# A change to a kernel

A Trainium2 kernel in Tile. Each change is traced through the code before it is run; then its result is given, and at the end why.

## The inputs

From the reference program:

~~~python
D_MODEL = 1024
BATCH = 1
SEQ = 1024
DEPTH = 1
D_MIX = D_MODEL
POOL_WIDTH = D_MIX // 4
POOL_WINDOWS = (2, 4, 8, 16)
N_POOL_GROUPS = len(POOL_WINDOWS)
POOL_GROUP_DIM = POOL_WIDTH // N_POOL_GROUPS
SSD_WIDTH = D_MIX - POOL_WIDTH
SSD_HEAD_DIM = 64
SSD_HEADS = SSD_WIDTH // SSD_HEAD_DIM
SSD_GROUPS = 4
SSD_HEADS_PER_GROUP = SSD_HEADS // SSD_GROUPS
SSD_STATE = 128
SSD_CONV = 4
SSD_CHUNK = 128
SSD_CONV_DIM = SSD_WIDTH + 2 * SSD_GROUPS * SSD_STATE
IN_PROJ_DIM = POOL_WIDTH + SSD_WIDTH + SSD_CONV_DIM + SSD_HEADS
N_EXPERT_GROUPS = 4
EXPERTS_PER_GROUP = 8
N_EXPERTS = N_EXPERT_GROUPS * EXPERTS_PER_GROUP
TOP_K = 2
EXPERT_FF = 512
MOE_BLOCK = 128
NORM_EPS = 1e-6
N_MIXERS = 4
HEAD_DIM = 64
N_Q_HEADS = D_MODEL // HEAD_DIM
N_KV_HEADS = 4
GQA_GROUP = N_Q_HEADS // N_KV_HEADS
ATTN_Q_DIM = N_Q_HEADS * HEAD_DIM
ATTN_KV_DIM = N_KV_HEADS * HEAD_DIM
ATTN_IN_DIM = ATTN_Q_DIM + 2 * ATTN_KV_DIM
SWA_WINDOW = 128
SWA_BLOCK = 128
MOBA_BLOCK = 256
def setup_inputs(seed=0):
    out = dict(first_inputs(seed))
    for name, value in second_inputs(seed + 1).items():
        if name != "x":
            out[name + "_2"] = value
    return out
def setup_inputs(seed=0):
    import zlib
    import numpy as np
    out = dict(_drawn_inputs(seed))
    spreads = {}
    factors = {'b_group': 6.06,
     'b_router': 4.984,
     'norm_mix_2': 5.799,
     'norm_ffn_2': 4.076,
     'swa_sinks_2': 31.464}
    for name, (base, spread) in spreads.items():
        noise = np.random.default_rng([zlib.crc32(name.encode()), seed]).standard_normal(out[name].shape)
        drawn = base * np.exp(spread * noise) if base else spread * noise
        out[name] = __import__('jax').numpy.asarray(drawn.astype(out[name].dtype))
    for name, factor in factors.items():
        out[name] = (out[name] * factor).astype(out[name].dtype)
    return out
~~~

## The kernel

This version passes the check below. Parts that the changes do not touch are left out, as marked.

~~~python
from collections import deque
from contextlib import ExitStack
import numpy as _np
import concourse.bacc as _bacc
import concourse.bass as bass
import concourse.tile as _tile
from concourse import mybir
from concourse.masks import make_identity
F32 = mybir.dt.float32
F32R = mybir.dt.float32r
BF16 = mybir.dt.bfloat16
I32 = mybir.dt.int32
# ... lines 13 to 20 left out
P = 128
# ... lines 22 to 26 left out
        self.k, self.slots, self.tiles = k, slots, {}
# ... lines 28 to 34 left out
class _K:
    def __init__(self, es, nc, tc, I, out, dump=None, stop=99):
        self.nc, self.tc, self.I, self.out = nc, tc, I, out
# ... lines 38 to 41 left out
        self.slab = ent(tc.tile_pool(name="slab", bufs=1))
# ... lines 43 to 45 left out
    def S(self, i, shape=(P, 1024), dt=F32):
        return self.slab.tile(list(shape), dt, name=f"s{i}")
# ... lines 48 to 54 left out
        return self.small.tile(list(shape), dt, name=name, bufs=1)
    def bank(self, tag, shape=(P, 512), dt=F32):
        return self.psum.tile(list(shape), dt, name=tag)
    def acc(self, shape=(P, 512)):
        t = self.bank(f"a{self.acc_i % 3}", shape)
        self.acc_i += 1
        return t
    def constants(self):
        nc, I = self.nc, self.I
        cr = self.S(31, [8, P])
        nc.sync.dma_start(cr, I["c"].rearrange("a (b p) -> (a b) p", p=P))
        self.ident = self.C("ident", [P, P])
        make_identity(nc, self.ident)
        pc = self.bank("t0")
        nc.tensor.transpose(pc[:, :8], cr, self.ident[:8, :8])
        self.cs = self.C("cs", [P, 8])
        nc.scalar.activation(self.cs, pc[:, :8], AF.Silu)
        self.ones = self.C("ones", [P, P])
        nc.vector.memset(self.ones, 1.0)
        self.mhalf = self.C("mhalf", [P, 1])
        nc.vector.memset(self.mhalf, -0.5)
        jp = self.S(13, [P, P], I32)
        nc.gpsimd.iota(jp, pattern=[[1, P]], base=0, channel_multiplier=-1)
        self.tri = self.C("tri", [P, P])
        nc.vector.tensor_scalar(self.tri, jp, 0.0, None, op0=ALU.is_ge)
        st = self.S(11, [P, P])
        st2 = self.S(12, [P, P])
        rows = lambda name, n: I[name].flatten_outer_dims().rearrange("a (b p) -> (a b) p", p=P) \
            if len(I[name].shape) > 1 else I[name].rearrange("(b p) -> b p", p=P)
        q = []
        self.vecs = {}
        r = 0
        for name, n in (("b_ada", 48), ("conv_w", 56), ("conv_b", 14)):
            q.append((st[r:r + n], rows(name, n)))
            self.vecs[name] = (0, r)
            r += n
        n1 = r
        r = 0
        for name, n in (("ssd_norm_w", 6), ("pool_scale", 2), ("final_norm_w", 8),
                        ("norm_mix_2", 8), ("norm_ffn_2", 8)):
            q.append((st2[r:r + n], rows(name, n)))
            self.vecs[name] = (1, r)
            r += n
        n2 = r
        self.vec_rows = (st, n1, st2, n2)
        self.dtb = self.C("dtb", [P, 12])
        self.sel = self.C("sel", [P, 12])
        nc.vector.tensor_reduce(self.sel, self.ident.rearrange("p (g c) -> p c g", g=4)[:, 0:12], axis=AX.X, op=ALU.add)
        self.wdt = self.S(22, [P, KC, 32])
        nc.gpsimd.memset(self.wdt, 0.0)
        self.sums, self.rr = self.C("sums", [P, 8, 2]), self.C("rr", [P, 8])
        self.alog = self.C("alog", [P, 12])
        self.dsk = self.C("dsk", [P, 6])
        self.br = self.C("br", [P, 36])
        self.sink = self.C("sink", [P, 16])
        q.append((self.wdt[:, :, 0:12], I["w_in"].rearrange("a (k p) n -> (a p) k n", p=P)[:, :, 2816:2828]))
        q.append((self.dtb, _view(I["dt_bias"], 0, [[0, P], [1, 12]])))
        q.append((self.alog, _view(I["a_log"], 0, [[0, P], [1, 12]])))
        for h in range(2):
            q.append((self.dsk[64 * h:64 * h + 64], _view(I["d_skip"], h, [[0, 64], [2, 6]])))
        q.append((self.br[:, 0:4], _view(I["b_group"], 0, [[0, P], [1, 4]])))
        q.append((self.br[:, 4:36], _view(I["b_router"], 0, [[0, P], [1, 32]])))
        q.append((self.sink, _view(I["swa_sinks_2"], 0, [[0, P], [1, 16]])))
        self.little = q
    def vec_cols(self):
        nc = self.nc
        st, n1, st2, n2 = self.vec_rows
        pv = self.bank("t0")
        nc.tensor.transpose(pv[:, :n1], st[:n1], self.ident[:n1, :n1])
        nc.tensor.transpose(pv[:, 128:128 + n2], st2[:n2], self.ident[:n2, :n2])
        self.vc = self.C("vc", [P, 160])
        nc.vector.tensor_copy(self.vc[:, :n1], pv[:, :n1])
        nc.vector.tensor_copy(self.vc[:, 128:128 + n2], pv[:, 128:128 + n2])
        one = self.vcol("b_ada", 8, 8)
        nc.vector.tensor_scalar(one, one, 1.0, None, op0=ALU.add)
    def vcol(self, name, j, n=1):
        b, r = self.vecs[name]
        o = 128 * b + r + j
        return self.vc[:, o:o + n]
    def ada_first(self):
# ... lines 135 to 144 stand in the diff
                nc.sync.dma_start(raw, self.w_ada[:, k, part * 1024:(part + 1) * 1024])
                if self.little and (part, k) != (1, 7):
                    nc.sync.dma_start(*self.little.pop(0))
# ... lines 148 to 161 stand in the diff
        pm = self.bank("t1")
        for h in range(n):
            for j in range(8):
                nc.tensor.matmul(pm[:, h * 8 + j:h * 8 + j + 1], acc[h][:, j * P:(j + 1) * P],
                                 self.ones[:, 0:1], start=True, stop=True)
        o = part * 8
        nc.vector.tensor_add(self.modc[:, o:o + 8 * n], pm[:, :8 * n], self.vcol("b_ada", o, 8 * n))
        for h in range(n):
            if part + h in (1, 4):
                s = self.modc[:, o + 8 * h:o + 8 * h + 8]
                nc.vector.tensor_scalar(s, s, 1.0, None, op0=ALU.add)
    def ada_rest(self, part, ks):
        nc = self.nc
        if ks[0] == 0:
            self.ada_acc = self.S(40 + part % 2)
        for k in ks:
            raw = self.S((37, 38, 39, 42, 35, 36)[self.ada_i % 6])
            self.ada_i += 1
            nc.sync.dma_start(raw, self.w_ada[:, k, part * 1024:(part + 1) * 1024])
            if k == 0:
                nc.vector.tensor_scalar(self.ada_acc, raw, self.cs[:, 0:1], None, op0=ALU.mult)
            elif k == ks[0]:
                nc.vector.scalar_tensor_tensor(self.ada_acc, raw, self.cs[:, k:k + 1], self.ada_acc,
                                               op0=ALU.mult, op1=ALU.add)
            else:
                nc.scalar.activation(raw, raw, AF.Copy, scale=self.cs[:, k:k + 1])
                nc.gpsimd.tensor_add(self.ada_acc, self.ada_acc, raw)
        if ks[-1] == KC - 1:
            self.ada_due.append((self.ada_acc, part))
    def rstd(self, ss, out, n):
        self.nc.vector.tensor_scalar(out, ss, 1.0 / n, EPS, op0=ALU.mult, op1=ALU.add)
        self.nc.gpsimd.tensor_tensor(out, out, self.mhalf[:out.shape[0]].to_broadcast(list(out.shape)), op=ALU.pow)
    def h_transposed(self, xn, t0, scale, hi, lo, ks=range(KC)):
        nc = self.nc
        for k in ks:
            pt = self.acc()
            for i in range(4):
                nc.tensor.transpose(pt[:, i * P:(i + 1) * P], xn[i][:, k * P:(k + 1) * P], self.ident)
            a, b = hi(k, t0 // 4), lo(k, t0 // 4)
            nc.scalar.activation(a, pt, AF.Copy, scale=scale[:, k:k + 1])
            nc.vector.scalar_tensor_tensor(b, pt, scale[:, k:k + 1], a, op0=ALU.mult, op1=ALU.subtract)
    def w_load(self, w, col, m, ring):
        i = self.wi
        self.wi += 1
        raw = self.S(ring[0][i % len(ring[0])], [P, KC, m])
        self.nc.sync.dma_start(raw, w[:, :, col:col + m])
        return raw, m, ring[1][i % len(ring[1])], ring[2][i % len(ring[2])]
    def w_split(self, loaded, share=False):
        raw, m, h, l = loaded
        hi, lo = self.S(h, [P, KC, m], F32R), self.S(l, [P, KC, m], F32R)
        self.nc.scalar.activation(hi, raw, AF.Copy)
        if share:
            self.nc.vector.tensor_sub(lo[:, 0:4], raw[:, 0:4], hi[:, 0:4])
            self.nc.gpsimd.tensor_sub(lo[:, 4:], raw[:, 4:], hi[:, 4:])
        else:
            self.nc.vector.tensor_sub(lo, raw, hi)
        return hi, lo
    def w_tile(self, w, col, m, ring):
        return self.w_split(self.w_load(w, col, m, ring))
    def proj_half(self, wt, m, hi, lo, h, evac):
        nc = self.nc
        wh, wl = wt
        ps = self.acc()
        for k in range(KC):
            for n, (a, b) in enumerate(((wh, hi), (wh, lo), (wl, hi))):
                nc.tensor.matmul(ps[:m], a[:, k, :], b(k, h),
                                 start=(k == 0 and n == 0), stop=(k == KC - 1 and n == 2))
        evac(h, ps)
    def proj_T(self, wt, m, hi, lo, evac):
        nc = self.nc
        wh, wl = wt
        ps = [self.acc(), self.acc()]
        for k in range(KC):
            for n, (a, b) in enumerate(((wh, hi), (wh, lo), (wl, hi))):
                for h in range(2):
                    nc.tensor.matmul(ps[h][:m], a[:, k, :], b(k, h),
                                     start=(k == 0 and n == 0), stop=(k == KC - 1 and n == 2))
        for h in range(2):
            evac(h, ps[h])
    def phase1(self):
        nc, I = self.nc, self.I
        self.wi = 0
        ring = ([16, 17], [18, 19], [20, 21])
        self.constants()
        self.modc = self.C("modc", [P, 48])
        self.w_ada = I["w_ada"].rearrange("a (k p) n -> (a p) k n", p=P)
        hi, lo = _Halves(self, (4, 5, 6, 7, 0, 1, 2, 3)), _Halves(self, (8, 9, 10, 11, 12, 13, 14, 15))
        sh1, sc1 = self.modc[:, 0:8], self.modc[:, 8:16]
        w_in = I["w_in"].rearrange("a (k p) n -> (a p) k n", p=P)
        dtb, alog, dsk = self.dtb, self.alog, self.dsk
        order = [(j, 1024 + j * P, P) for j in (0, 1, 2, 6, 7, 10, 11, 3, 4, 5, 8, 9, 12, 13)]
        order += [(f"u{j}", j * P, P) for j in range(2)] + [(f"z{j}", 256 + j * P, P) for j in range(3)]
        ready = {}
        def weights(name):
            while name not in ready or order:
                done = name in ready
                n, col, m = order.pop(0)
                ready[n] = self.w_tile(w_in, col, m, ring)
                if done:
                    break
            return ready.pop(name)
        xt, xT, rs = [], [self.S(23 + k) for k in range(8)], {}
        dtT = self.S(36)
        E = mybir.EngineType
        def load_x(t):
            xt.append(self.S((0, 1, 2, 3, 37, 38, 39, 40)[t]))
            nc.sync.dma_start(xt[t], I["x"][0, t * P:(t + 1) * P, :])
        def load_w():
            n, col, m = order.pop(0)
# ... lines 271 to 277 stand in the diff
            nc.scalar.activation(xt[t], xt[t], AF.Copy, scale=rs[t])
        def turn(h, k, name):
            banks[h, k] = self.bank(name)
            for i in range(4):
                nc.tensor.transpose(banks[h, k][:, i * P:(i + 1) * P], xt[4 * h + i][:, k * P:(k + 1) * P], self.ident)
        def put(h, k):
            raw, g = xT[k][:, h * 512:h * 512 + 512], 32 * (k % 4)
            nc.scalar.activation(raw, banks[h, k], AF.Identity, scale=sc1[:, k:k + 1], bias=sh1[:, k:k + 1])
            nc.vector.tensor_copy(hi(k, h), raw)
            self.hold = (nc.gpsimd if k in LOWS else nc.vector).tensor_sub(lo(k, h), raw, hi(k, h))
            if k == 0:
                banks[h] = self.bank("t0")
            nc.tensor.matmul(banks[h][g:g + 32], self.wdt[:, k], raw, start=(k < 4), stop=(k >= 4))
        def part_of(ps, wt, k, h):
            wh, wl = wt
            for n, (a, b) in enumerate(((wh, hi), (wh, lo), (wl, hi))):
# ... lines 294 to 329 stand in the diff
            ps = {}
            for k in range(8):
                if k:
                    put(0, k)
                if k == 1:
                    ps[0, 0] = self.bank("r1")
                if k:
                    part_of(ps[0, 0], ready[0], k - 1, 0)
                if k in (1, 3):
                    square(6 + k // 2)
                if k in (1, 2, 4, 6):
                    norm(4 + k // 2)
            part_of(ps[0, 0], ready[0], 7, 0)
            evac_dt(0)
            ready[1] = self.w_split(wr[1], True)
            nc.scalar.activation(cols(0, 0), ps[0, 0], AF.Copy)
            names = ("t2", "t1", "a0", "a1", "a2", "r0", "t2", "t1")
            for k in range(6):
# ... lines 348 to 366 stand in the diff
                part_of(ps[1, 1], ready[1], k, 1)
            nc.scalar.activation(cols(1, 1), ps[1, 1], AF.Copy)
        pd = self.bank("t0")
        for c in range(8):
            nc.tensor.matmul(pd[:, c * 12:(c + 1) * 12], dtT[:, c * P:(c + 1) * P], self.sel, start=True, stop=True)
        xv = self.S(32, [P, 96])
        nc.vector.tensor_tensor(xv.rearrange("p (c h) -> p c h", h=12), pd[:, :96].rearrange("p (c h) -> p c h", h=12),
                                dtb[:, None, :].to_broadcast([P, 8, 12]), op=ALU.add)
        e = self.S(33, [P, 96])
        u = self.S(34, [P, 96])
        u2 = self.S(35, [P, 96])
        nc.vector.scalar_tensor_tensor(e, xv, -1.0, xv, op0=ALU.mult, op1=ALU.min)
        nc.scalar.activation(e, e, AF.Exp)
        nc.vector.tensor_scalar(u, e, 2.0, None, op0=ALU.add)
        nc.vector.reciprocal(u, u)
        nc.vector.tensor_mul(u, u, e)
        nc.vector.tensor_mul(u2, u, u)
        nc.vector.tensor_scalar(e, u2, 1.0 / 17, 1.0 / 15, op0=ALU.mult, op1=ALU.add)
        for n in (13, 11, 9, 7, 5, 3, 1):
            nc.vector.tensor_mul(e, e, u2)
            nc.vector.tensor_scalar(e, e, 1.0 / n, None, op0=ALU.add)
        nc.vector.tensor_mul(e, e, u)
        nc.vector.tensor_scalar(xv, xv, 0.0, None, op0=ALU.max)
        keep = self.S(22)
        dt = keep[:, 768:864].rearrange("p (c h) -> p c h", h=12)
        dtf = dt.rearrange("p c h -> p (c h)")
        nc.vector.scalar_tensor_tensor(dtf, e, 2.0, xv, op0=ALU.mult, op1=ALU.add)
        nc.scalar.activation(alog, alog, AF.Exp)
        dta = self.S(31, [P, 8, 12])
        nc.vector.scalar_tensor_tensor(dta, dt, -1.0, alog[:, None, :].to_broadcast([P, 8, 12]),
                                       op0=ALU.mult, op1=ALU.mult)
        dtaf = dta.rearrange("p c h -> p (c h)")
        pa = self.bank("t1")
        nc.tensor.matmul(pa[:, 0:96], self.tri, dtaf, start=True, stop=True)
        nc.tensor.matmul(pa[:, 128:224], self.ones, dtaf, start=True, stop=True)
        acs = keep[:, 864:960].rearrange("p (c h) -> p c h", h=12)
        dte = self.C("dte", [P, 8, 12])
        cdec = self.C("cdec", [P, 8, 12])
        nc.vector.tensor_copy(acs.rearrange("p c h -> p (c h)"), pa[:, 0:96])
        nc.vector.tensor_copy(cdec.rearrange("p c h -> p (c h)"), pa[:, 128:224])
        nc.vector.tensor_sub(dte, cdec, acs)
        nc.scalar.activation(dte, dte, AF.Exp)
        nc.scalar.activation(cdec, cdec, AF.Exp)
        xsT = [None] * 6
        BT = [None] * 4
        CT = [None] * 4
        slot_of = {}
        for j in range(6):
            slot_of[j] = 23 + j
        for j in range(4):
            slot_of[6 + j] = 29 + j
            slot_of[10 + j] = 33 + j
        self.ci = 0
        self.ada_due, self.ada_wait, self.ada_i = [], False, 0
        ada_plan = [(part, [0, 1, 2, 3]) if s == 0 else (part, [4, 5, 6, 7])
                    for part in (2, 3, 4, 5) for s in range(2)]
        def xbc(j):
            wt = weights(j) if j > 1 else None
            if len(self.ada_due) > 0 and self.ada_wait:
                a, part = self.ada_due.pop(0)
                self.ada_finish([a], part)
            self.ada_wait = len(self.ada_due) > 0
            if ada_plan:
                with ExitStack() as es:
                    if j == 0:
                        es.enter_context(self.tc.issue_after(self.hold.ins))
                        es.enter_context(self.tc.issue_after(self.hold_act.ins))
                    self.ada_rest(*ada_plan.pop(0))
            ci = cin[self.ci % 2]
            self.ci += 1
            dst = self.S(slot_of[j])
            cw = lambda tap: self.vcol("conv_w", tap * 14 + j)
            def evac(h, ps):
                nc.scalar.activation(ci[:, 4 + h * 512:4 + (h + 1) * 512], ps, AF.Copy)
            if j > 1:
                self.proj_T(wt, P, hi, lo, evac)
            nc.vector.tensor_scalar(dst, ci[:, 4:1028], cw(3), self.vcol("conv_b", j),
                                    op0=ALU.mult, op1=ALU.add)
            for tap in (2, 1, 0):
                nc.vector.scalar_tensor_tensor(dst, ci[:, 1 + tap:1025 + tap], cw(tap), dst,
# ... lines 447 to 450 left out
            elif j < 10:
# ... lines 452 to 456 left out
        def ssd(p, c):
# ... lines 458 to 460 left out
            for i in range(3):
                nc.tensor.transpose(pt[:, i * P:(i + 1) * P], xsT[3 * p + i][:, cs], self.ident)
# ... lines 463 to 466 left out
            for g in range(2):
                nc.tensor.transpose(pc[:, 256 + g * P:256 + (g + 1) * P], BT[2 * p + g][:, cs], self.ident)
            pr = [self.bank("r0"), self.bank("r1")]
            for i in range(6):
                nc.tensor.transpose(pr[i // 3][:, (i % 3) * P:(i % 3 + 1) * P],
                                    acs[:, c, 6 * p + i:6 * p + i + 1].to_broadcast([P, P]), self.ident)
# ... lines 473 to 476 left out
            nc.scalar.activation(bt, pc[:, 256:512], AF.Copy)
# ... lines 478 to 526 left out
        def u_tile(j):
            wt = weights(f"u{j}")
            uT[j] = self.S(29 + j)
            self.proj_T(wt, P, hi, lo,
                        lambda h, ps: nc.scalar.activation(uT[j][:, h * 512:(h + 1) * 512], ps, AF.Copy))
# ... lines 532 to 555 left out
        def pool_map(j, h):
            ps = self.acc()
            sl = slice(h * 512, h * 512 + 512)
            nc.tensor.matmul(ps, wp[j], uT[j][:, sl], start=True, stop=True)
            sc = self.vcol("pool_scale", j)
            nc.scalar.activation(hi(j, h), ps, AF.Copy, scale=sc)
# ... lines 562 to 568 left out
        def group_norm(p, h):
# ... lines 570 to 581 left out
            for jj in (0, 2, 1):
                j = 3 * p + jj
                ps = self.acc()
                for i in range(4):
                    src = rb[:, i, :] if jj == 1 else r2[:, i, jj // 2:jj // 2 + 1].to_broadcast([P, P])
                    nc.tensor.transpose(ps[:, i * P:(i + 1) * P], src, self.ident)
                nc.vector.scalar_tensor_tensor(yT[j][:, sl], yT[j][:, sl], self.vcol("ssd_norm_w", j), ps,
                                               op0=ALU.mult, op1=ALU.mult)
        def split_y(js, h):
            sl = slice(h * 512, h * 512 + 512)
            for j in js:
                nc.scalar.activation(hi(2 + j, h), yT[j][:, sl], AF.Copy)
# ... lines 594 to 608 left out
        for c, j in enumerate((3, 4, 5, 8, 9, 12, 13)):
# ... lines 610 to 620 left out
        for j in range(3):
            self.proj_T(weights(f"z{j}"), P, hi, lo, z_evac(j))
            for _ in range(2):
# ... lines 624 to 663 left out
    def bcast_row(self, cols, slot):
        dst = self.S(slot)
        self.bcast_into(dst, cols)
        return dst
    def bcast_into(self, dst, cols):
        nc = self.nc
        for h in range(2):
            ps = self.acc()
            for j in range(4):
                nc.tensor.transpose(ps[:, j * P:(j + 1) * P],
                                    cols[:, 4 * h + j:4 * h + j + 1].to_broadcast([P, P]), self.ident)
            nc.scalar.activation(dst[:, h * 512:(h + 1) * 512], ps, AF.Copy)
    def w_rows(self, src, half, k, raw_slot, hi_slot, lo_slot):
        nc = self.nc
        raw = self.S(raw_slot)
# ... lines 679 to 681 left out
        nc.scalar.activation(hi, raw, AF.Copy)
        nc.vector.tensor_sub(lo, raw, hi)
        return hi, lo
    def out_weights(self, half, slots, raws):
# ... lines 686 to 688 left out
        for k in range(8):
# ... lines 690 to 692 left out
            nc.scalar.activation(w[:, 0], raw, AF.Copy)
# ... lines 694 to 696 left out
    def phase2_weights(self):
        nc = self.nc
        def g1row(half):
            dst = self.W("m", [P, 512])
            ps = self.acc()
            for j in range(4):
                nc.tensor.transpose(ps[:, j * P:(j + 1) * P],
                                    self.modc[:, 16 + 4 * half + j:17 + 4 * half + j].to_broadcast([P, P]), self.ident)
            nc.scalar.activation(dst, ps, AF.Copy)
# ... lines 706 to 708 left out
    def phase2(self):
        nc, I = self.nc, self.I
        V = nc.vector
        def tile_half(t, half, W, g):
            sl = slice(half * 512, half * 512 + 512)
            ps = self.acc()
            for k in range(8):
                for n, (a, b) in enumerate(((self.ychi, 0), (self.ychi, 1), (self.yclo, 0))):
# ... lines 717 to 721 left out
        def load_x(t):
            xt = self.S((18, 19, 20, 21, 43, 44, 17, 22)[t])
            nc.sync.dma_start(xt, I["x"][0, t * P:(t + 1) * P, :])
            self.x1.append(xt)
        for t in range(4):
            load_x(t)
# ... lines 728 to 730 left out
        for t in range(4, 8):
            load_x(t)
# ... lines 733 to 738 left out
        for t in range(7):
# ... lines 740 to 743 left out
            if t == 5:
                for _ in self.route(0, 4):
                    pass
        with self.tc.manual_schedule(engines={E.DVE, E.Activation, E.Pool}):
# ... lines 748 to 754 left out
            def some(n):
                for _ in range(n):
# ... lines 757 to 768 left out
            mm(7, "a0")
            some(20)
            lg(7)
            for _ in self.route(6, 8):
# ... lines 773 to 776 left out
    def router_start(self):
        nc, I, tc = self.nc, self.I, self.tc
# ... lines 779 to 801 left out
        V.tensor_sub(strict, self.tri, self.ident)
# ... lines 803 to 836 left out
        self.sc2b = self.bcast_row(self.modc[:, 32:40], 37)
        self.sh2b = self.bcast_row(self.modc[:, 24:32], 38)
# ... lines 839 to 843 left out
        V.tensor_tensor(self.wr, wr, self.modc[:, 32:40, None].to_broadcast([P, KC, 36]), op=ALU.mult)
        pl = self.bank("t0")
        for k in range(KC):
            nc.tensor.matmul(pl[:, 0:36], self.modc[:, 24 + k:25 + k].to_broadcast([P, P]), wr[:, k, :],
# ... lines 848 to 854 left out
    def logit_parts(self):
# ... lines 856 to 865 left out
        def tr(t, h):
# ... lines 867 to 869 left out
            for k in range(4):
                nc.tensor.transpose(pr[:, k * P:(k + 1) * P], self.x1[t][:, (4 * h + k) * P:(4 * h + k + 1) * P],
                                    self.ident)
            nc.scalar.activation(hT[t][:, h], pr, AF.Copy)
# ... lines 874 to 891 left out
    def h2_rows(self, t, e):
# ... lines 893 to 897 left out
        else:
            nc.scalar.activation(h2, self.x1[t], AF.Copy, scale=r)
# ... lines 900 to 905 left out
    def route(self, t0, t1):
# ... lines 907 to 909 left out
        io, _, strict, onesb, _, _, iom = self.rt[:7]
# ... lines 911 to 918 left out
        def top1(src, m, oh, mx):
            V.tensor_reduce(mx, src, axis=AX.X, op=ALU.max)
            yield
            V.tensor_tensor(oh, src, bc(mx, m), op=ALU.is_ge)
            yield
            V.scalar_tensor_tensor(oh, oh, -100.0, row(io, m), op0=ALU.mult, op1=ALU.add)
            yield
            V.tensor_reduce(ix, oh, axis=AX.X, op=ALU.min)
            yield
            V.tensor_tensor(oh, row(iom, m), bc(ix, m), op=ALU.is_equal)
            yield
        goh = A(f"goh{t0}", [P, n, 4])
        yield from top1(gl, 4, goh, self.gmx[:, ts_])
# ... lines 932 to 935 left out
        yield from top1(em, 32, oh[:, 0, ts_], self.m1[:, ts_])
        V.scalar_tensor_tensor(em, oh[:, 0, ts_], -3e30, em, op0=ALU.mult, op1=ALU.add)
        yield from top1(em, 32, oh[:, 1, ts_], self.m2[:, ts_])
# ... lines 939 to 949 left out
    def dispatch(self):
# ... lines 951 to 959 left out
        id32 = self.ident[0:E_, 0:E_]
# ... lines 961 to 997 left out
        self.hold_act = nc.scalar.activation(rk, self.pk[:, 0:256].rearrange("p (t e) -> p t e", e=32), AF.Copy)
        at, ov = A("at", [P, 8, 32]), A("ov", [P, 8, 32])
        V.tensor_tensor(ov, rk, caprow, op=ALU.is_ge)
        V.tensor_tensor(at, rk, baserow, op=ALU.add)
        V.tensor_scalar(tl[:, 0:NTAIL], io[0:E_, 0:NTAIL], pi[0:E_, 0:1], None, op0=ALU.is_ge)
        nc.tensor.matmul(pi[0:1, 64:96], ioc[0:E_], poh, start=True, stop=True)
        nc.tensor.matmul(pi[0:1, 96:96 + NTAIL + 1], self.ones[0:E_, 0:1], tl, start=True, stop=True)
# ... lines 1005 to 1010 left out
        V.tensor_tensor(at, at, ov, op=ALU.add)
# ... lines 1012 to 1035 left out
        pt = self.bank("a0")
        qs = [0, 1, 2, 3, 4, 5, 8, 9, 10, 11, 12, 13, 14, 15, 6, 7]
        for i, q in enumerate(qs):
# ... lines 1039 to 1058 left out
        for i, (G, n) in enumerate(((2, self.N64), (4, self.N32))):
# ... lines 1060 to 1064 left out
        def parts_of(src, bank):
            for G, n in ((2, self.N64), (4, self.N32)):
                c, M = self.cut[G], P // G
                o = c - (NB - 16)
                for g in range(G):
                    nc.tensor.matmul(bank[M * g:M * g + M, o:o + n], self.ident[0:M, 0:M], src[0:M, c:c + n],
# ... lines 1071 to 1073 left out
        for i, (G, n) in enumerate(((2, self.N64), (4, self.N32))):
# ... lines 1075 to 1078 left out
    def gates(self):
# ... lines 1080 to 1104 left out
        nc.scalar.activation(gb, gr, AF.Copy)
# ... lines 1106 to 1108 left out
        for i, part in enumerate((gb, gl_)):
            V.tensor_tensor(gv[i], boh, part[:, :, None].to_broadcast([P, 16, NCOL]), op=ALU.mult)
        pg3 = self.bank("a2")
# ... lines 1112 to 1132 left out
    def phase4(self):
        nc, I = self.nc, self.I
# ... lines 1135 to 1138 left out
        self.bcast_into(self.g2b, self.modc[:, 40:48])
# ... lines 1140 to 1148 left out
        PAIRS = (("a0", "a1"), ("a2", "t0"), ("t1", "t2"))
# ... lines 1150 to 1168 left out
        def weights(src):
# ... lines 1170 to 1174 left out
            with ExitStack() as es:
# ... lines 1176 to 1178 left out
                nc.scalar.activation(hi, raw, AF.Copy)
# ... lines 1180 to 1192 left out
        def rows(b, n):
# ... lines 1194 to 1198 left out
            for h in range(2):
                pr = rbank()
                for k in range(4):
                    nc.tensor.transpose(pr[:, k * P:(k + 1) * P], x[:, (4 * h + k) * P:(4 * h + k + 1) * P], self.ident)
                nc.scalar.activation(xh[:, h], pr, AF.Copy)
                V.tensor_sub(xl[:, h], pr, xh[:, h])
            return xh, xl
        def up(bs, wsrc, n=None):
            xs = [rows(b, min(P, n - P * i) if n else P) for i, b in enumerate(bs)]
            ps = [pair() for b in bs]
            for k in range(KC):
                wh, wl = weights(wsrc(k))
                s = slice((k % 4) * P, (k % 4 + 1) * P)
                for (xh, xl), pp in zip(xs, ps):
                    for n, (a, w) in enumerate(((xh, wh), (xh, wl), (xl, wh))):
# ... lines 1214 to 1223 left out
        def down(bs, acts, wsrc, cap=None, last=False):
            at = []
            for act in acts:
                pt = rbank()
                for k in range(4):
                    nc.tensor.transpose(pt[:, k * P:(k + 1) * P], act[:, k * P:(k + 1) * P], self.ident)
                aT = self.S(self.aring[self.ai % len(self.aring)], [P, 2, 512], F32R)
                self.ai += 1
                nc.scalar.activation(aT[:, 0], pt, AF.Copy)
# ... lines 1233 to 1235 left out
            for k in range(4):
                wh, wl = weights(wsrc(k))
                s = slice(k * P, (k + 1) * P)
                for aT, pp in zip(at, ps):
                    for n, (a, w) in enumerate(((0, wh), (0, wl), (1, wh))):
# ... lines 1241 to 1243 left out
            for i, (b, pp) in enumerate(zip(bs, ps)):
# ... lines 1245 to 1247 left out
                for h in range(2):
# ... lines 1249 to 1252 left out
                    else:
                        nc.scalar.activation(y[:, sl], pp[h], AF.Copy, scale=self.gt[:, b:b + 1])
# ... lines 1255 to 1257 left out
        def up_small(b, n, G, wsrc):
# ... lines 1259 to 1263 left out
            for k in range(8):
                nc.tensor.transpose(pr[:, k * M:(k + 1) * M], x[0:M, k * P:(k + 1) * P], self.ident[0:M, 0:M])
            nc.scalar.activation(xT, pr[:, 0:8 * M].rearrange("p (k m) -> p k m", m=M), AF.Copy)
# ... lines 1267 to 1276 left out
        def down_small(b, act, G, wsrc):
# ... lines 1278 to 1280 left out
            for c in range(nch):
                nc.tensor.transpose(pt[:, c * P:(c + 1) * P], act[:, c * P:(c + 1) * P], self.ident)
            aT = self.S(self.aring[self.ai % len(self.aring)], [P, nch, P])
            self.ai += 1
            nc.scalar.activation(aT, pt[:, 0:nch * P].rearrange("p (c n) -> p c n", n=P), AF.Copy)
# ... lines 1286 to 1306 left out
        for pi, p in enumerate(order):
# ... lines 1308 to 1365 left out
    def phase5(self):
        nc, I = self.nc, self.I
# ... lines 1368 to 1372 left out
        G.tensor_mul(fm, self.vcol("norm_mix_2", 0, 8), self.vcol("final_norm_w", 0, 8))
# ... lines 1374 to 1386 left out
        def turn(t, ks, banks):
            for k in ks:
                nc.tensor.transpose(banks[k][:, (t % 4) * P:(t % 4 + 1) * P], x[t][:, k * P:(k + 1) * P], self.ident)
        def split(h, k, banks):
            a, b = hi(k, h), lo(k, h)
            nc.scalar.activation(a, banks[k], AF.Copy, scale=fm[:, k:k + 1])
            V.scalar_tensor_tensor(b, banks[k], fm[:, k:k + 1], a, op0=ALU.mult, op1=ALU.subtract)
        def square(t, src, i):
            junk = self.W("hraw", [P, 1024], BF16)
            nc.scalar.activation(junk, src[t], AF.Square, accum_out=sums[:, t, i:i + 1])
# ... lines 1397 to 1404 left out
        def root_row(h):
            pt = self.bank("t0")
            for i in range(4):
                nc.tensor.transpose(pt[:, i * P:(i + 1) * P], rr[:, 4 * h + i:4 * h + i + 1].to_broadcast([P, P]),
                                    self.ident)
            nc.scalar.activation(rrow[:, h * 512:(h + 1) * 512], pt, AF.Copy, scale=0.125)
# ... lines 1411 to 1419 left out
        with self.tc.manual_schedule(engines={E.DVE, E.Activation, E.Pool}):
            b0 = [self.acc() for _ in range(3)] + [self.bank(n) for n in ("t0", "t1", "t2", "r0", "r1")]
            for t in range(4):
                turn(t, range(8), b0)
                scaled(t, G if t == 1 else V)
                square(t, x, 0)
                if t != 1:
                    square(t, z, 1)
                if t == 2:
                    square(1, z, 1)
# ... lines 1430 to 1436 left out
            for t in range(4, 8):
                turn(t, range(4), b1)
                scaled(t, G if t in (4, 6) else V)
                square(t, x, 0)
            self.proj_half(qw[1], P, hi, lo, 0, q_evac(1))
            b1.append(self.bank("t0"))
            for t in range(4, 8):
                turn(t, [4], b1)
# ... lines 1445 to 1448 left out
            for t in range(4, 8):
                turn(t, range(5, 8), b1)
            for k in range(5, 8):
                split(1, k, b1)
            for t in range(4, 8):
                square(t, z, 1)
# ... lines 1455 to 1490 left out
        for k in range(2):
# ... lines 1492 to 1495 left out
            nc.scalar.activation(wh, raw, AF.Copy)
# ... lines 1497 to 1501 left out
        SB = (("a0", "a1"), ("r0", "r1"))
        def v_proj(t):
            if t % 4 == 0:
                vs[t // 4] = self.S((32, 41)[t // 4], [P, 4, 256])
            ps = self.bank("t1" if t in (1, 3) else "a2")
            for k in range(8):
                wh, wl = wv[k // 4]
                for n, (a, b) in enumerate(((hi, wh), (hi, wl), (lo, wh))):
                    nc.tensor.matmul(ps[:, 0:256], a.of(k, t), b[:, k % 4, :],
                                     start=(k == 0 and n == 0), stop=(k == 7 and n == 2))
            return lambda: nc.scalar.activation(vs[t // 4][:, t % 4, :], ps[:, 0:256], AF.Copy, scale=rr[:, t:t + 1])
# ... lines 1513 to 1548 left out
        def turn(idx):
            out = []
            s_ = sc.pop(idx)
            for kt in range(2 if idx >= 4 else 1):
                pt = self.bank(f"t{kt}", [P, 4, P])
                for i in range(4):
                    nc.tensor.transpose(pt[:, (i % 2) * 2 + i // 2, :], s_[:, i, kt * P:(kt + 1) * P], self.ident)
                pT = self.W(("m", "hraw")[kt], [P, 4, P])
                if kt == 0:
                    nc.scalar.activation(pT, pt, AF.Copy)
                else:
                    V.tensor_copy(pT, pt)
                out.append(pT)
            return out
        def values(idx, pTs):
# ... lines 1564 to 1566 left out
            po = self.bank((("a2", "t2") if b else ("t1", "t2"))[idx % 2], [P, 2, P])
            nkt = len(pTs)
            for kt, pT in enumerate(pTs):
# ... lines 1570 to 1576 left out
        with self.tc.manual_schedule(engines={E.PE, E.DVE, E.Activation, E.Pool}):
            low = None
            for it in range(32 + LAG):
                done = it - LAG
                if done >= 0:
                    pT = turn(done)
# ... lines 1583 to 1594 left out
                if done >= 0:
                    nc.scalar.activation(oh_, po, AF.Copy)
# ... lines 1597 to 1610 left out
    def phase6(self):
        nc, I = self.nc, self.I
# ... lines 1613 to 1619 left out
        nf = self.vcol("norm_ffn_2", 0, 8)
# ... lines 1621 to 1623 left out
        bfree = deque(("a0", "a1", "a2", "t0", "t1", "t2", "r0", "r1"))
        held = {}
# ... lines 1626 to 1628 left out
        def put(*keys):
            for k in keys:
                free.append(held.pop(k))
        def bank():
            tag = bfree.popleft()
            return tag, self.bank(tag)
# ... lines 1635 to 1640 left out
        first = {j: min(i for i, q in enumerate(seq) if q[0] == j) for j in range(FF)}
# ... lines 1642 to 1658 left out
        def prep(i):
# ... lines 1660 to 1665 left out
            A.activation(t[:, 0], src, AF.Copy)
# ... lines 1667 to 1670 left out
            for k, n in (("g", {1, 2}), ("u", {4}), ("s12", {5, 6}), ("s34", {7, 3})):
                if n <= d and p in n:
                    put((k, j))
        def product(i):
# ... lines 1675 to 1678 left out
            for k in range(4):
                for n, (a, b) in enumerate(((0, 0), (0, 1), (1, 0))):
                    nc.tensor.matmul(ps, t[:, a, k], xs[k][:, b], start=(k == 0 and n == 0), stop=(k == 3 and n == 2))
            put(("w", i))
        def evac(i):
# ... lines 1684 to 1691 left out
            def u1():
                s["u1"] = self.W("m", [P, H])
                A.activation(s["u1"], ps(1), AF.Copy)
# ... lines 1695 to 1716 left out
            def out():
                nc.sync.dma_start(fd[j * P:(j + 1) * P, :], s["act"])
                put(("act", j))
# ... lines 1720 to 1726 left out
        def norm(t):
            nc.sync.dma_start(self.h2d[t * P:(t + 1) * P, :], x[t])
            ss = self.W("ss", [P, 2])
            for h in range(2):
                junk = self.W("hraw", [P, H])
                A.activation(junk, x[t][:, half(h)], AF.Square, accum_out=ss[:, h:h + 1])
            r = self.W("rs", [P, 1])
            V.tensor_add(r, ss[:, 0:1], ss[:, 1:2])
            self.rstd(r, r, D)
            xn[t] = get(("xn", t))
            V.tensor_scalar(xn[t], x[t], r, None, op0=ALU.mult)
        def turned(h, k):
            tag, pt = bank()
            for i in range(4):
                nc.tensor.transpose(pt[:, i * P:(i + 1) * P], xn[4 * h + i][:, k * P:(k + 1) * P], self.ident)
            return tag, pt
        def parts(name, k, src):
            X.setdefault(name, {})[k] = t = get((name, k), (P, 2, H), F32R)
            A.activation(t[:, 0], src, AF.Copy)
# ... lines 1746 to 1752 left out
        def dead(name):
            put((name, "f", 0), (name, "f", 1))
        def half0(k):
            for name, c in (("b11", k), ("b21", k + 4)):
                tag, pt = turned(0, c)
                b = temp(name, k)
                A.activation(b, pt, AF.Copy, scale=nf[:, c:c + 1])
                bfree.append(tag)
                parts(name, k, b)
        def half1(k):
# ... lines 1763 to 1766 left out
            A.activation(b, pb, AF.Copy, scale=nf[:, k + 4:k + 5])
# ... lines 1768 to 1775 left out
        def fetch():
# ... lines 1777 to 1780 left out
            A.activation(hi, raw, AF.Copy)
            V.tensor_sub(lo, raw, hi)
            put("raw")
            ad[n, j] = hi, lo
        with self.tc.manual_schedule(engines={E.PE, E.DVE, E.Activation, E.Pool}):
            for t in range(8):
                ps = [bank(), bank()]
                for k in range(8):
                    for n, (a, b) in enumerate(((oh, 0), (oh, 1), (ol, 0))):
# ... lines 1790 to 1792 left out
                    if t in (4, 5) and k in (3, 7):
                        half0(2 * (t - 4) + k // 4)
                        if t == 5 and k == 7:
                            for i in range(4):
                                put(("xn", i))
# ... lines 1798 to 1808 left out
                norm(t)
# ... lines 1810 to 1825 left out
            for i in range(4, 8):
                put(("xn", i))
# ... lines 1828 to 1852 left out
            for i in range(6, len(seq)):
# ... lines 1854 to 1861 left out
                if i + 1 == len(seq) or seq[i][0] == FF - 1:
                    put(*((self.PAIRS[p][1], k) for k in range(4)))
# ... lines 1864 to 1871 left out
            for ci, js in enumerate(chunks):
# ... lines 1873 to 1876 left out
                for t in range(8):
# ... lines 1878 to 1883 left out
                    for ji, j in enumerate(js):
                        for n, (a, b) in enumerate(((0, 0), (0, 1), (1, 0))):
# ... lines 1886 to 1891 left out
                    if last:
# ... lines 1893 to 1896 left out
                        put("o")
                for j in js:
                    put(("a", "h", j), ("a", "l", j), ("d", "h", j), ("d", "l", j))
def _build(nc, tc, I, out, dump=None, stop=99):
# ... lines 1901 to 1917 left out
    I = {n: nc.dram_tensor(n, a.shape, mybir.dt.from_np(a.dtype), kind="ExternalInput").ap() for n, a in arrays.items()}
# ... lines 1919 to 1925 left out
_NAMES = ("x", "c", "w_ada", "b_ada", "w_in", "w_pool", "pool_scale", "conv_w", "conv_b", "dt_bias", "a_log",
# ... lines 1927 to 1929 left out
~~~

## The check

Each version is built for the chip and then run in the instruction-level simulator with its race detector on. The run must end, and the outputs must be finite and agree with the reference within bounds. A version can fail by a data race, a semaphore race, a deadlock, NaN or inf, wrong values, a read of memory that it has not written, or a refusal by the build. The simulator fills memory that was never written with NaN and refuses most reads of bytes that still belong to an earlier tile. Tile gives a tile its slot at its first write; tiles of one tag take their slots in the order in which the code first writes them, while other ready work may be reordered; a deadlock over slots is found when the kernel is built.

## Change 1, to the kernel above

~~~diff
--- before.py
+++ after.py
@@ -135,10 +135,7 @@
         nc, I = self.nc, self.I
         acc = [self.S(42), self.S(41)]
         ring = tuple(range(31, 37)) + tuple(range(23, 31)) + (20, 21)
-        pm = self.bank("a2", [P, 4, 8])
-        def columns(i, m, c):
-            for j in range(8):
-                nc.tensor.matmul(pm[:, i, j:j + 1], m[:, j * P:(j + 1) * P], c, start=True, stop=True)
+        pm = self.bank("a2", [P, 2, 8])
         for part in range(2):
             for k in range(8):
                 raw = self.S(ring[8 * part + k])
@@ -148,14 +145,15 @@
                 c = self.cs[:, k:k + 1]
                 if k == 0:
                     nc.vector.tensor_scalar(acc[part], raw, c, None, op0=ALU.mult)
-                elif k < 7:
+                else:
                     nc.vector.scalar_tensor_tensor(acc[part], raw, c, acc[part], op0=ALU.mult, op1=ALU.add)
-                else:
-                    columns(2 * part, acc[part], self.ones[:, 0:1])
-                    columns(2 * part + 1, raw, c)
                 if (part, k) == (1, 4):
                     self.vec_cols()
-        return pm
+                yield
+            for j in range(8):
+                nc.tensor.matmul(pm[:, part, j:j + 1], acc[part][:, j * P:(j + 1) * P], self.ones[:, 0:1],
+                                 start=True, stop=True)
+        nc.vector.tensor_add(self.modc[:, 0:16], pm.rearrange("p a b -> p (a b)"), self.vcol("b_ada", 0, 16))
     def ada_finish(self, acc, part):
         nc = self.nc
         n = len(acc)
@@ -271,7 +269,7 @@
             return self.w_load(w_in, col, m, ring)
         def square(t):
             rs[t] = self.rr[:, t:t + 1]
-            nc.vector.scalar_tensor_tensor(self.S(12 + t % 4), xt[t], 1.0, xt[t], op0=ALU.mult,
+            nc.vector.scalar_tensor_tensor(self.S(13 + t % 3), xt[t], 1.0, xt[t], op0=ALU.mult,
                                            op1=ALU.mult, accum_out=rs[t])
             self.rstd(rs[t], rs[t], D)
         def norm(t):
@@ -294,36 +292,36 @@
                 nc.tensor.matmul(ps, a[:, k, :], b(k, h), start=(k == 0 and n == 0), stop=(k == KC - 1 and n == 2))
         def evac_dt(h):
             self.hold_act = nc.scalar.activation(dtT[:, h * 512:h * 512 + 512], banks[h], AF.Copy)
-        LOWS = (2, 5)
+        LOWS, XAT = (2, 5), 8
         banks = {}
         cin = [self.S(43 + i, [P, 1028]) for i in range(2)]
         for t_ in cin:
             nc.vector.memset(t_[:, 0:4], 0.0)
         cols = lambda j, h: cin[j][:, 4 + h * 512:4 + (h + 1) * 512]
-        for t in range(4):
-            load_x(t)
         with self.tc.manual_schedule(engines={E.PE, E.DVE, E.Activation, E.Pool}):
-            for t in range(4):
-                square(t)
-                norm(t)
             names = ("r0", "r1", "t2", "t1", "a0", "a1", "a2", "r0")
-            for k in range(6):
-                turn(0, k, names[k])
-            pm = self.ada_first()
+            for n, _ in enumerate(self.ada_first()):
+                if n < XAT:
+                    continue
+                t = n - XAT
+                if t < 4:
+                    load_x(t)
+                if 0 < t < 5:
+                    square(t - 1)
+                    norm(t - 1)
+                    for k in range(6):
+                        if t == 1:
+                            banks[0, k] = self.bank(names[k])
+                        nc.tensor.transpose(banks[0, k][:, (t - 1) * P:t * P], xt[t - 1][:, k * P:(k + 1) * P], self.ident)
             wr = [load_w()]
             for t in range(4, 8):
                 load_x(t)
             wr.append(load_w())
             while self.little:
                 nc.sync.dma_start(*self.little.pop(0))
-            mod = [self.modc[:, 8 * part:8 * part + 8] for part in range(2)]
-            for part in range(2):
-                nc.vector.tensor_add(mod[part], pm[:, 2 * part], self.vcol("b_ada", 8 * part, 8))
+            put(0, 0)
             square(4)
-            for part in range(2):
-                nc.vector.tensor_add(mod[part], mod[part], pm[:, 2 * part + 1])
             square(5)
-            put(0, 0)
             ready[0] = self.w_split(wr[0], True)
             turn(0, 6, "a2")
             turn(0, 7, "r0")
@@ -348,19 +346,15 @@
                 turn(1, k, names[k])
             ps[1, 0] = self.bank("r1")
             for k in range(8):
+                put(1, k)
                 part_of(ps[1, 0], ready[1], k, 0)
+                if k in (2, 3):
+                    turn(1, 4 + k, names[4 + k])
+            nc.scalar.activation(cols(1, 0), ps[1, 0], AF.Copy)
+            evac_dt(1)
+            ps[0, 1] = self.bank("a0")
             for k in range(8):
-                put(1, k)
-                if k < 2:
-                    turn(1, 6 + k, names[6 + k])
-                if k == 2:
-                    nc.scalar.activation(cols(1, 0), ps[1, 0], AF.Copy)
-                    ps[0, 1] = self.bank("a0")
-                if k > 1:
-                    part_of(ps[0, 1], ready[0], k - 2, 1)
-            for k in (6, 7):
                 part_of(ps[0, 1], ready[0], k, 1)
-            evac_dt(1)
             nc.scalar.activation(cols(0, 1), ps[0, 1], AF.Copy)
             ps[1, 1] = self.bank("a1")
             for k in range(8):
~~~

### Trace

1. Hunks in order.
- `ada_first` head: `pm` on bank tag a2 becomes `[P, 2, 8]`; `columns` goes.
- `ada_first` body: k = 7 is accumulated on DVE like the others; the function becomes a generator with a `yield` per k; 8 matmuls per part follow; one DVE add writes `modc[:, 0:16]`.
- `square`: scratch slots 12..15 become 13..15.
- First half of the manual block: x loads, squares, norms and transposes interleave with the generator from n = 8; banks r0, r1, t2, t1, a0, a1 are filled one x tile at a time; `put(0, 0)` moves before `square(4)`.
- Second half: `put(1, k)` pairs with `part_of(ps[1, 0], ...)`; turns of k = 6, 7 move to trips 2 and 3; ps[0, 1] runs after.

2. Generator trips. n = 0..7 are part 0 and hit `continue`. n = 8 is (1, 0): before its body, resumption emits part 0's matmuls; then t = 0 gives `load_x(0)`. n = 9 gives `load_x(1)`, square, norm and transposes of tile 0. n = 11 does `load_x(3)` and tile 2; n = 12 has t = 4, so no load and tile 3. n = 13..15 do nothing. The last resumption emits part 1's matmuls and the add. `xt` has length 4 when `load_x(4)` runs, so the index `xt[t]` agrees.

3. Does anything read a small vector before it is loaded? `little` has 3 + 5 + 1 + 2 + 2 + 2 + 1 = 16 entries. One is popped per trip except (1, 7), so 15 go, and `while self.little` takes the last. The eight rows for `st` and `st2` go at n = 0..7; `vec_cols` runs at (1, 4), n = 12. `wdt` is entry 8, popped at n = 8, and first read in `put(0, 0)`. Each reader is traced after its writer, so Tile orders them.

4. Is `modc` right? `vec_cols` adds 1.0 to `vcol("b_ada", 8, 8)`, so the shift/scale pair needs only the bias. The add reads `pm` as 16 contiguous columns, part 0 then part 1, with `vcol("b_ada", 0, 16)`; that matches `sh1 = modc[:, 0:8]` and `sc1 = modc[:, 8:16]`. The weighted sum over all eight k is in `acc[part]`, and the ones column sums its partitions: the same mathematics in fp32. Only one operand of the add is PSUM, which VectorE allows.

5. PSUM flags in a2. Part 0's matmuls each have start and stop, and part 1's arrive trips later with start. The Trainium skill's PSUM page says `first_mm` clears the bits of the bank, not its data, so part 0's columns survive. No column is accumulated into twice.

6. Slot s12. `st2` holds s12 from n = 3 until `vec_cols` at n = 12, while `square(0)` now runs at n = 9. With the old index, square(0) would need s12 while `st2` still waits for its reader later on the same queues. The new `13 + t % 3` gives 13, 14, 15, 13 for t = 0..3, so s12 is untouched. s13's earlier owner is `jp`, last read by the `tri` instruction in `constants`. `st` keeps s11 until `vec_cols`; its next owner `lo(6, 0)` comes at put k = 6, later.

7. Later squares: 4 to s14, 5 to s15, 6 to s13 (trip k = 1), 7 to s14 (trip k = 3). `lo(2, 1)`, `lo(4, 1)`, `lo(6, 1)` take s13, s14, s15 at `put(1, 2)`, `put(1, 4)`, `put(1, 6)`. Each scratch is finished on DVE before that put. The body of `_Halves` is left out, and this rests partly on it.

8. Raw ring: 31..36, 23..30, 20, 21 gives 16 distinct slots. s31 had `cr`, read by the early transpose. `xT` (23..30) and `dtT` (36) are created earlier but first written at puts and `evac_dt`, after the raw readers. s20 and s21 become `lo` weight parts at `w_split`, after n = 14 and 15 are consumed. Every wait on this ring looks back.

9. First-half banks. t0: `pc`, then `pv` at n = 12, then `banks[0]` in `put(0, 0)`; first-write order matches. a2: `pm`, then `turn(0, 6, "a2")`, which waits for the add already traced. r0: `banks[0, 0]` is read by `put(0, 0)` before `turn(0, 7, "r0")`. r1: `banks[0, 1]` is read by `put(0, 1)` before ps[0, 0] at k = 1. Could the fixed PE order close a loop? n = 9 transposes need `norm(0)`, which needs `square(0)`, which follows only earlier DVE work; none waits on a later PE instruction.

10. In-place norm. `square(t - 1)` reads `xt` on DVE, `norm(t - 1)` overwrites it on ACT with `rs` as scale, and the transposes read it afterwards. The dependencies follow trace order. `hi(0..7, 1)` reuse slots 0..3, first at `put(1, 0)`, after `turn(0, 7)` has been issued as the last reader of `xt[0..3]`.

11. Second half, k = 0: `put(1, 0)` reads t2 and opens t0 (freed by `evac_dt(0)`); `part_of` accumulates in r1, freed by the evacuation of ps[0, 0]. k = 2: `turn(1, 6, "t2")` follows `put(1, 0)`. k = 3: `turn(1, 7, "t1")` follows `put(1, 1)`. Puts 6 and 7 come at k = 6, 7, after those turns. ps[0, 1] takes a0 after `put(1, 2)`; ps[1, 1] takes a1 after `put(1, 3)`. All `hi(k, 1)` and `lo(k, 1)` exist before `part_of(ps[0, 1], ready[0], k, 1)`.

12. `evac_dt(1)` follows all eight dt matmuls, so t0 is complete. `hold_act` still precedes the evacuations of ps[0, 1] and ps[1, 1], and `hold` is still the DVE subtraction of `put(1, 7)`; `issue_after` in `xbc` therefore hangs on the same instructions as before. The raws in slots 37..39 need the last `turn(1, 7)`, which lies earlier still.

13. Weighing. No operand is illegal and no order was found missing. The riskiest new access is the square scratch running beside the live `st2`; `self.S(13 + t % 3)` closes it. Next is the r1/t2/t1/a0 reuse in the second half, closed by puts, and for r1 by the evacuation of ps[0, 0], preceding each new tile. Rounding moves in the order of fp32 sums and in the k = 7 products, now formed on DVE. The forecast is a pass.

Verdict before the run: it passes the check (chance of passing: 90 in 100).

### Result

The version passed the check.

## Why change 1 passed

A near version deadlocked:

~~~text
DeadlockException: Deadlock detected!
Tile s37_609 (needed by I-610, InstDMACopy from kernel.py::178) is waiting for a slot of tag 's37' (without tag= or offset=, a tile's tag is its name) of pool 'slab' (bufs=1); all of that tag's slots are held by s37_265.
Tile s38_612 (needed by I-613, InstDMACopy from kernel.py::178) is waiting for a slot of tag 's38' (without tag= or offset=, a tile's tag is its name) of pool 'slab' (bufs=1); all of that tag's slots are held by s38_267.
[cut]
~~~

From that version to this one:

~~~diff
--- before.py
+++ after.py
@@ -270,5 +270,5 @@
         def square(t):
             rs[t] = self.rr[:, t:t + 1]
-            nc.vector.scalar_tensor_tensor(self.S(12 + t % 4), xt[t], 1.0, xt[t], op0=ALU.mult,
+            nc.vector.scalar_tensor_tensor(self.S(13 + t % 3), xt[t], 1.0, xt[t], op0=ALU.mult,
                                            op1=ALU.mult, accum_out=rs[t])
             self.rstd(rs[t], rs[t], D)
~~~

It could most easily have broken at slot s12. `st2 = self.S(12, [P, P])` is first written when its first row is popped at n = 3, and is last read by the transpose `st2[:n2]` in `vec_cols()` at n = 12. The change moves `square(0)` to n = 9, between the two.

With `self.S(12 + t % 4)`, square(0) needs s12. The block fixes PE's order, and tile 0's transposes at n = 9 stand before that `st2` transpose. They wait for `norm(0)`, which waits for square(0), which waits for s12, whose holder needs the later PE transpose: a cycle. `self.S(13 + t % 3)` uses only s13 to s15, so none forms.

The near version differs only in that index. Its visible message names s37 and s38, not s12. These are likely downstream: `ada_rest` loads waiting for the slots of xt[4] and xt[5], whose readers sit behind the stall. The s12 cycle is therefore read from the code.

The old kernel was safe with `12 + t % 4`: squares 0 to 3 stood before `ada_first()`, so square(0) wrote s12 before st2's first row load.

The deciding rule has two halves: that a tile takes its slot at first write comes from the check's text, and that the slot is freed only after the tile's last reader is how Tile releases a tile, once all its accessors are done.

The trace in hindsight. Step 6 decided it: it set square(0) at n = 9 against `st2`, held from n = 3 to n = 12, and named the old index as the hazard. It left the PE link implicit ("later on the same queues"): tile 0's transposes precede the `st2` transpose. The counts hold: 16 little entries, 15 popped in the loop, 16 ring slots, squares 4 to 7 on s14, s15, s13, s14. Step 7 rests partly on the left-out body of `_Halves`, as it says. The pass settles, in the build and the simulator, the doubts over raw-ring slots, PSUM tag reuse and the `modc` sum; it settles nothing about the chip.

To carry over. When a change moves work between a tile's first write and its last read under a fixed engine order, check that no moved scratch shares that tile's slot, and whether the last reader stands behind the moved work on any fixed queue.
